# A change to a kernel

A Trainium2 kernel in Tile. Each change is traced through the code before it is run; then its result is given, and at the end why.

## The inputs

From the reference program:

~~~python
D_MODEL = 1024
BATCH = 1
SEQ = 512
DEPTH = 2
N_A_LAYERS = DEPTH // 2
N_B_LAYERS = DEPTH - N_A_LAYERS
SSM_EXPAND = 2
SSM_D_INNER = SSM_EXPAND * D_MODEL
SSM_HEAD_DIM = 64
SSM_HEADS = SSM_D_INNER // SSM_HEAD_DIM
SSM_GROUPS = 4
SSM_HEADS_PER_GROUP = SSM_HEADS // SSM_GROUPS
SSM_STATE = 128
SSM_CONV = 4
SSM_CHUNK = 128
SSM_CONV_DIM = SSM_D_INNER + 2 * SSM_GROUPS * SSM_STATE
SSM_IN_DIM = 2 * SSM_D_INNER + 2 * SSM_GROUPS * SSM_STATE + SSM_HEADS
SB_HEADS = 16
SB_HEAD_DIM = 64
SB_WIDTH = SB_HEADS * SB_HEAD_DIM
SB_BLOCK = 128
D_FF = 2816
FFN_CONV = 3
PLE_DIM = 256
NORM_EPS = 1e-6
SSM_NORM_EPS = 1e-5
kernel_name = "yoco_mamba2_stickbreak_hybrid"
~~~

The reference program's inputs, by name, type and shape:

~~~text
x: float32 [1, 512, 1024]
p: float32 [2, 1, 512, 256]
attn_norm: float32 [2, 1024]
ffn_norm: float32 [2, 1024]
ple_norm: float32 [2, 1024]
ssm_in_proj: float32 [1, 1024, 5152]
ssm_conv_w: float32 [1, 4, 3072]
ssm_conv_b: float32 [1, 3072]
ssm_dt_bias: float32 [1, 32]
ssm_a_log: float32 [1, 32]
ssm_d: float32 [1, 32]
ssm_norm: float32 [1, 2048]
ssm_out_proj: float32 [1, 2048, 1024]
kv_norm: float32 [1024]
w_kv: float32 [1024, 2048]
w_q: float32 [1, 1024, 1024]
w_o: float32 [1, 1024, 1024]
ffn_up: float32 [2, 1024, 5632]
ffn_conv_w: float32 [2, 3, 5632]
ffn_conv_b: float32 [2, 5632]
ffn_down: float32 [2, 2816, 1024]
ple_gate: float32 [2, 1024, 1024]
ple_proj: float32 [2, 256, 1024]
final_norm: float32 [1024]
~~~

## The kernel

This version passes the check below. Parts that the changes do not touch are left out, as marked.

~~~python
from contextlib import ExitStack, nullcontext
from functools import partial
import numpy as np
import concourse.bass as bass
import concourse.tile as tile
from concourse import mybir
from concourse._compat import with_exitstack
F32 = mybir.dt.float32
F32R = mybir.dt.float32r
AF = mybir.ActivationFunctionType
ALU = mybir.AluOpType
P = 128
T = 512
NCH = 4
KD = 8
NG = 4
NHEAD = 32
PRI = 60
MASKED = -(2.0 ** 100)
def _plan():
    def full(name, kt, ms):
        return [(name, k, m) for m in ms for k in range(kt)]
    o = full("in", 8, list(range(32, 40)) + [16, 17, 18, 19, 20])
    for q in range(11):
        o += full("in", 8, [q, 21 + q])
    o += full("in", 8, range(11, 16))
    o += [("out", k, m) for m in range(3) for k in range(8)]
    o += [("out", k, m) for m in range(3) for k in range(8, 12)] + full("out", 12, [3])
    o += [("out", k, m) for m in range(4) for k in range(12, 16)]
    o += full("out", 16, range(4, 8))
    for i in "01":
        o += full("up" + i, 8, [f for j in range(22) for f in (j, 22 + j)])
        o += full("dn" + i, 22, range(8))
        o += full("pp" + i, 2, range(8))
        o += full("pg" + i, 8, range(8))
        if i == "0":
            o += full("q", 8, [0]) + full("k", 8, [0]) + full("v", 8, [0])
            o += full("q", 8, [1])
            for p in range(8):
                if p < 7:
                    o += full("k", 8, [p + 1]) + full("v", 8, [p + 1])
                if p < 6:
                    o += full("q", 8, [p + 2])
            o += full("o", 6, range(3)) + [("o", 6, m) for m in range(3)] + full("o", 7, [3, 4, 5])
            o += [("o", 7, m) for m in range(6)] + full("o", 8, [6, 7])
    assert len(o) % 8 == 0
    return o
PLAN = _plan()
NUNIT = len(PLAN) // 8
PRM = {}
_o = 0
for _n, _w in (
    ("fn0", 8), ("pn0", 8), ("an1", 8), ("fn1", 8), ("pn1", 8), ("kvn", 8), ("fin", 8),
    ("scw", 96), ("scb", 24), ("fcw0", 132), ("fcb0", 44), ("fcw1", 132), ("fcb1", 44),
    ("snw", 16), ("dsk", 16), ("dtb", 32), ("alog", 32),
):
    PRM[_n] = (_o, _o + _w)
    _o += _w
NPRM = _o
class Weights:
    def __init__(self, nc, pool, src, ahead=2):
        self.nc, self.pool, self.src, self.ahead = nc, pool, src, ahead
        self.units, self.made, self.pos, self.gains = {}, 0, 0, {}
    def make(self, u, between=None):
        nc = self.nc
        raw = self.pool.tile([P, 8, P], F32, tag="raw", name="raw", bufs=3)
        cuts = 2 if u < 1 else 1
        parts = [slice(c * 8 // cuts, (c + 1) * 8 // cuts) for c in range(cuts)]
        for c, part in enumerate(parts):
            nc.sync.dma_start(
                out=raw[:, part].rearrange("p k m -> p (k m)"),
# ... lines 72 to 80 left out
        hi = self.pool.tile([P, 8, P], F32R, tag="whi", name="whi", bufs=3)
        lo = self.pool.tile([P, 8, P], F32R, tag="wlo", name="wlo", bufs=3)
        for c, part in enumerate(parts):
            e = nc.gpsimd if name == "in" and (u == 0 and c or 2 < u and (u < 16 or u % 2)) else nc.vector
            nc.scalar.copy(out=hi[:, part], in_=raw[:, part])
            e.tensor_tensor(out=lo[:, part], in0=raw[:, part], in1=hi[:, part].bitcast(F32), op=ALU.subtract)
        self.units[u] = (hi, lo)
    def next(self, what):
        assert PLAN[self.pos] == what, (PLAN[self.pos], what)
        u, i = divmod(self.pos, 8)
        while self.made < min(NUNIT, u + 1 + self.ahead):
            self.make(self.made)
            self.made += 1
        self.pos += 1
        hi, lo = self.units[u]
        return hi[:, i], lo[:, i]
@with_exitstack
def tile_yoco(ctx: ExitStack, tc: tile.TileContext, xT, pT, prm, cst, csb, wdt, wts, out, dbg=None):
    nc = tc.nc
    V, G, A, PE = nc.vector, nc.gpsimd, nc.scalar, nc.tensor
    const = ctx.enter_context(tc.tile_pool(name="const", bufs=1))
    wp = ctx.enter_context(tc.tile_pool(name="wp", bufs=3))
    sb = ctx.enter_context(tc.tile_pool(name="sb", bufs=1))
    dram = ctx.enter_context(tc.tile_pool(name="dram", bufs=1, space=bass.MemoryType.DRAM))
    ps = ctx.enter_context(tc.tile_pool(name="ps", bufs=1, space=bass.MemoryType.PSUM))
    ctx.enter_context(tc.manual_schedule(engines={mybir.EngineType.PE}))
    def H(dt=F32, shape=(P, T), name="h"):
        return sb.tile(list(shape), dt, tag="H", name=name, bufs=44)
    def S(tag, bufs, dt=F32, name=None):
        return sb.tile([P, T], dt, tag=tag, name=name or tag, bufs=bufs)
    def acc_bank(name="acc"):
        return ps.tile([P, T], F32, tag="acc", name=name, bufs=3)
    def aux_bank(name="aux"):
        return ps.tile([P, T], F32, tag="aux", name=name, bufs=5)
    wg = const.tile([P, KD + KD * NHEAD], F32, name="wg")
    nc.sync.dma_start(out=wg, in_=wdt)
    ga, wd = wg[:, 0:KD], wg[:, KD:].rearrange("p (k m) -> p k m", k=KD)
    wdr = const.tile([P, KD, 2 * NHEAD], F32R, name="wdr")
    A.copy(out=wdr[:, :, 0:NHEAD], in_=wd)
    V.tensor_tensor(
        out=wdr[:, :, NHEAD:], in0=wd, in1=wdr[:, :, 0:NHEAD].bitcast(F32), op=ALU.subtract
    )
    xt, xl = [], iter(range(KD))
    def load_x():
        for _ in range(KD // 2):
            x_k = sb.tile([P, T], F32, tag="X", name="x_k", bufs=8)
            nc.sync.dma_start(out=x_k, in_=xT[:, next(xl)])
            xt.append(x_k)
    wt = Weights(nc, wp, wts)
    wt.make(0, load_x)
    wt.made = 1
    pm = const.tile([P, NPRM], F32, name="pm")
    ct = const.tile([P, 288], F32, name="ct")
    ident, tri, id2 = ct[:, 0:128], ct[:, 128:256], ct[:, 256:288]
    onesr = const.tile([P, P], F32R, name="onesr")
    ones = onesr.bitcast(F32)
    mhalf = const.tile([P, 4], F32, name="mhalf")
    G.memset(mhalf, -0.5)
    def par(n):
        return pm[:, PRM[n][0]:PRM[n][1]]
    hi_act = [None]
    def split(src, gain=None, hi_eng="a", lo_eng="v", hi=None, lo=None):
        hi = hi or H(F32R, name="hi")
        lo = lo or H(F32R, name="lo")
        if gain is None:
            (A.copy if hi_eng == "a" else V.tensor_copy)(out=hi, in_=src)
            (V if lo_eng == "v" else G).tensor_tensor(out=lo, in0=src, in1=hi.bitcast(F32), op=ALU.subtract)
        else:
            if hi_eng == "a":
                hi_act[0] = A.activation(out=hi, in_=src, func=AF.Identity, scale=gain)
            else:
                V.tensor_scalar(out=hi, in0=src, scalar1=gain, scalar2=None, op0=ALU.mult)
            V.scalar_tensor_tensor(
                out=lo, in0=src, scalar=gain, in1=hi.bitcast(F32), op0=ALU.mult, op1=ALU.subtract
            )
        return hi, lo
    def product(acc, name, m, ks, rhs, start=True, stop=True, hooks=None):
        ks = list(ks)
        for n, k in enumerate(ks):
            if hooks and n in hooks:
                hooks[n]()
            wh, wl = wt.next((name, k, m))
            xh, xl = rhs[k]
            PE.matmul(acc, lhsT=wl, rhs=xh, start=start and n == 0, stop=False)
            PE.matmul(acc, lhsT=wh, rhs=xl, start=False, stop=False)
            PE.matmul(acc, lhsT=wh, rhs=xh, start=False, stop=stop and n == len(ks) - 1)
    class Norm:
        def __init__(self, n, eps, kt, late=False):
            self.n, self.eps, self.kt, self.k, self.r = n, eps, kt, 0, None
            self.late, self.acc = late, S("acc_sq", 1)
        def add(self, src, cuts=1):
            last = self.k == self.kt - 1
            t = self.acc if self.k == 0 else S("sq", 2)
            for c in range(cuts):
                cs = slice(c * T // cuts, (c + 1) * T // cuts)
                A.activation(out=t[:, cs], in_=src[:, cs], func=AF.Square)
            self.sq = t
            if self.k and not (last and self.late):
                G.tensor_tensor(out=self.acc, in0=self.acc, in1=t, op=ALU.add)
            self.k += 1
        def sums(self):
            pt = aux_bank("nsum")
            for n, a in enumerate([self.acc, self.sq] if self.late else [self.acc]):
                for c in range(NCH):
                    PE.matmul(
                        pt[:, c:c + 1], lhsT=a[:, c * P:(c + 1) * P], rhs=ones[:, 0:1],
                        start=n == 0 and c == 0, stop=n == int(self.late) and c == NCH - 1, skip_group_check=True,
                    )
            with tc.high_priority(offset=100):
                self.scales(pt)
        def scales(self, pt):
            ms = const.tile([P, NCH], F32, tag="ms", name="ms", bufs=2)
            V.tensor_scalar(
                out=ms, in0=pt[:, 0:NCH], scalar1=1.0 / self.n, scalar2=self.eps, op0=ALU.mult, op1=ALU.add
            )
            G.tensor_tensor(out=ms, in0=ms, in1=mhalf, op=ALU.pow)
            cut = [slice(c * P, (c + 1) * P) for c in range(NCH)]
            if self.late:
                self.dg = [S("dg", 2)]
                for c, cs in enumerate(cut):
                    if c % 2:
                        A.activation(out=self.dg[0][:, cs], in_=ident, func=AF.Identity, scale=ms[:, c:c + 1])
                    else:
                        V.tensor_scalar(
                            out=self.dg[0][:, cs], in0=ident, scalar1=ms[:, c:c + 1], scalar2=None, op0=ALU.mult
                        )
                return
            hi, lo = self.dg = S("dg", 2, F32R), S("dg", 2, F32R)
            for c, cs in enumerate(cut):
                V.tensor_scalar(out=hi[:, cs], in0=ident, scalar1=ms[:, c:c + 1], scalar2=None, op0=ALU.mult)
                V.scalar_tensor_tensor(
                    out=lo[:, cs], in0=ident, scalar=ms[:, c:c + 1], in1=hi[:, cs].bitcast(F32),
                    op0=ALU.mult, op1=ALU.subtract,
                )
        def spread(self):
            self.pr = aux_bank("nspr")
            for n, a in enumerate(self.dg):
                PE.matmul(
                    self.pr, lhsT=ones if self.late else onesr, rhs=a, start=n == 0, stop=n == len(self.dg) - 1
                )
            self.r = S("r", 2)
            A.copy(out=self.r, in_=self.pr)
    def residual(k, acc, norm, gain):
        V.tensor_tensor(out=xt[k], in0=acc, in1=xt[k], op=ALU.add)
        r = split(xt[k], gain)
        norm.add(xt[k])
        return r
    LO = [slice(0, 64), slice(64, 128)]
    n0 = Norm(1024, 1e-6, KD)
    xg = []
    for k in range(KD):
        xg.append(split(xt[k], ga[:, k:k + 1], hi_eng="va"[k % 2]))
    last_hi = hi_act[0]
    dt_ps = aux_bank()
    b0 = acc_bank()
    for k in range(KD):
        for i in range(2):
            PE.matmul(
                dt_ps[0:64], lhsT=wdr[:, k], rhs=xg[k][i], start=k == 0 and i == 0, stop=k == KD - 1 and i == 1,
            )
        product(b0, "in", 32, [k], xg, start=k == 0, stop=k == KD - 1)
    for k in range(KD):
        with tc.issue_after(last_hi.ins) if k > 2 else nullcontext():
            n0.add(xt[k])
    nc.sync.dma_start(out=ct, in_=cst)
    nc.sync.dma_start(out=pm, in_=prm)
    V.tensor_scalar(out=onesr, in0=ident, scalar1=0.0, scalar2=1.0, op0=ALU.mult, op1=ALU.add)
    for a in (par("scw"), par("scb")):
        V.tensor_scalar(out=a, in0=a, scalar1=0.5, scalar2=None, op0=ALU.mult)
# ... lines 250 to 252 left out
        V.tensor_scalar(out=cw, in0=cw, scalar1=0.5, scalar2=None, op0=ALU.mult)
        V.tensor_scalar(out=cb, in0=cb, scalar1=0.5, scalar2=None, op0=ALU.mult)
    def conv(acc, r, w, b, taps, f):
        t = S("t", 2)
        V.tensor_tensor(out=t, in0=acc, in1=r, op=ALU.mult)
# ... lines 258 to 266 left out
        return c
    def xbc_ps(f, hooks=None):
        acc = acc_bank()
        product(acc, "in", 16 + f, range(KD), xg, hooks=hooks)
        return acc
    def xbc(f, acc=None):
        acc = acc or xbc_ps(f)
        with tc.high_priority(offset=PRI):
            return silu_conv(f, acc)
    def silu_conv(f, acc):
        c = conv(acc, n0.r, par("scw"), par("scb"), 4, f)
        th = S("th", 1)
        A.activation(out=th, in_=c, func=AF.Tanh)
        o = H(name="xbc") if f < 16 else sb.tile([P, T], F32, tag="X", name="bc", bufs=8)
        V.scalar_tensor_tensor(out=o, in0=th, scalar=1.0, in1=c, op0=ALU.add, op1=ALU.mult)
        return o
# ... lines 283 to 285 left out
    with tc.high_priority(offset=200):
        V.tensor_tensor(out=dtr[0:64], in0=dt_ps[0:64], in1=n0.r[0:64], op=ALU.mult)
    bT = [xbc(16, b0), xbc(17, b1), xbc(18, b2)]
    tok = H(shape=(P, 4, P), name="tok")
    dt, acs, dst, esum = (tok[:, i] for i in range(4))
# ... lines 291 to 294 left out
    def dt_part1():
        pt = aux_bank()
        for c in range(NCH):
            PE.matmul(
                pt[:, c * 32:(c + 1) * 32], lhsT=dtr[0:64, c * P:(c + 1) * P], rhs=id2[0:64], start=True, stop=True
            )
        with tc.high_priority(offset=400):
            dt_chain(pt)
# ... lines 303 to 307 left out
        V.tensor_scalar(out=mx, in0=xd, scalar1=0.0, scalar2=None, op0=ALU.max)
        V.scalar_tensor_tensor(out=u, in0=mx, scalar=-2.0, in1=xd, op0=ALU.mult, op1=ALU.add)
        A.activation(out=u, in_=u, func=AF.Exp)
        V.tensor_scalar(out=sx, in0=u, scalar1=2.0, scalar2=None, op0=ALU.add)
        V.reciprocal(out=sx, in_=sx)
        V.tensor_tensor(out=sx, in0=sx, in1=u, op=ALU.mult)
        V.tensor_tensor(out=s2, in0=sx, in1=sx, op=ALU.mult)
        V.tensor_scalar(out=q_, in0=s2, scalar1=1.0 / 15, scalar2=None, op0=ALU.mult)
        for k in (13, 11, 9, 7, 5, 3):
            V.scalar_tensor_tensor(out=q_, in0=q_, scalar=1.0 / k, in1=s2, op0=ALU.add, op1=ALU.mult)
        V.scalar_tensor_tensor(out=q_, in0=q_, scalar=1.0, in1=sx, op0=ALU.add, op1=ALU.mult)
        V.scalar_tensor_tensor(out=dt, in0=q_, scalar=2.0, in1=mx, op0=ALU.mult, op1=ALU.add)
        A.activation(out=ea[:, 0:NHEAD], in_=par("alog"), func=AF.Exp)
# ... lines 321 to 324 left out
    def dt_part2():
        pa = aux_bank()
        PE.matmul(pa[:, 0:P], lhsT=tri, rhs=adt, start=True, stop=True)
        PE.matmul(pa[:, P:2 * P], lhsT=ones, rhs=adt, start=True, stop=True)
        V.tensor_copy(out=acs, in_=pa[:, 0:P])
        V.tensor_tensor(out=dst, in0=pa[:, P:2 * P], in1=acs, op=ALU.subtract)
        A.activation(out=dst, in_=dst, func=AF.Exp)
        A.activation(out=esum, in_=pa[:, P:2 * P], func=AF.Exp)
    rows = dram.tile([NHEAD, T], F32, name="rows")
    def dt_part3():
        pr = aux_bank()
        for c in range(NCH):
            PE.transpose(out=pr[0:NHEAD, c * P:(c + 1) * P], in_=acs[:, c * 32:(c + 1) * 32], identity=ident)
        rs = S("t", 2, name="rs")
        V.tensor_copy(out=rs[0:NHEAD], in_=pr[0:NHEAD])
        nc.sync.dma_start(out=rows, in_=rs[0:NHEAD])
    bT.append(xbc(19, xbc_ps(19, hooks={3: dt_part1})))
    cT = [xbc(20), xbc(21), xbc(22, xbc_ps(22, hooks={6: dt_part2})), xbc(23, xbc_ps(23, hooks={4: dt_part3}))]
    def heads(a, g):
        return lambda c: a[:, c * 32 + g * 8:c * 32 + g * 8 + 8].unsqueeze(2).to_broadcast([P, 8, 64])
    def v8(a):
        return a.rearrange("p (h d) -> p h d", h=8)
    xs = {}
    GRP, ROWS, PAIR = {}, {}, {}
# ... lines 349 to 362 left out
        A.copy(out=btok[:, 0:3 * P], in_=pb[:, 0:3 * P])
        GRP[g] = dict(cb=cb, btok=btok, xr=[], xrd=[], prev=[None])
    def grp_x(g, c):
        px = aux_bank("px")
        for j in range(4):
            PE.transpose(out=px[:, j * P:(j + 1) * P], in_=xs[4 * g + j][:, c * P:(c + 1) * P], identity=ident)
        x_c = H(name="xr")
        with tc.high_priority(offset=150):
            V.tensor_tensor(out=v8(x_c), in0=v8(px), in1=heads(dt, g)(c), op=ALU.mult)
            GRP[g]["xr"].append(x_c)
            if c < NCH - 1:
                xd_c = H(name="xrd")
                G.tensor_tensor(out=v8(xd_c), in0=v8(x_c), in1=heads(dst, g)(c), op=ALU.mult)
                GRP[g]["xrd"].append(xd_c)
    def grp_s(g, c):
        G_ = GRP[g]
        pst = aux_bank("pst")
        PE.matmul(pst, lhsT=G_["btok"][:, c * P:(c + 1) * P], rhs=G_["xrd"][c], start=True, stop=True)
        st = H(name="st")
        if c == 0:
            A.copy(out=st, in_=pst)
        else:
            G.tensor_tensor(out=v8(st), in0=v8(G_["prev"][c]), in1=heads(esum, g)(c), op=ALU.mult)
            V.tensor_tensor(out=st, in0=pst, in1=st, op=ALU.add)
        G_["prev"].append(st)
    def load_rows(q):
        ROWS[q] = []
        for h in (2 * q, 2 * q + 1):
            d = S("d", 6)
            nc.sync.dma_start(out=d, in_=rows[h:h + 1].to_broadcast([P, T]))
            ROWS[q].append(d)
# ... lines 394 to 411 left out
    def pair_b(q, sz):
# ... lines 413 to 415 left out
        py = aux_bank("py")
# ... lines 417 to 426 left out
        V.tensor_tensor(out=e[:, P:], in0=po[:, P:], in1=e[:, P:], op=ALU.mult)
# ... lines 428 to 431 left out
        G.tensor_tensor(out=y[:, P:], in0=y[:, P:], in1=e[:, P:], op=ALU.add)
        V.scalar_tensor_tensor(out=y, in0=sz, scalar=0.5, in1=y, op0=ALU.mult, op1=ALU.mult)
        return y
    def z_tile(q, hooks=None):
        acc = acc_bank()
        product(acc, "in", q, range(KD), xg, hooks=hooks)
        t = S("t", 2)
        V.tensor_tensor(out=t, in0=acc, in1=n0.r, op=ALU.mult)
        th = S("th", 1)
        A.activation(out=th, in_=t, func=AF.Tanh, scale=0.5)
        o = H(name="sz")
        V.scalar_tensor_tensor(out=o, in0=th, scalar=1.0, in1=t, op0=ALU.add, op1=ALU.mult)
        return o
    gn = [None] * 16
    gts, gnorm = {}, {}
    def grp_norm(g):
        for j in range(4):
            f = 4 * g + j
            V.scalar_tensor_tensor(
                out=gts[f], in0=gts[f], scalar=par("snw")[:, f:f + 1], in1=gnorm[g].r, op0=ALU.mult, op1=ALU.mult
            )
            if dbg:
                dbg("g", f, gts[f])
            gn[f] = split(gts[f], hi=S("ot", 8, F32R) if f < 8 else None)
# ... lines 456 to 465 left out
    accs = []
    nrm = Norm(1024, 1e-6, KD)
    for q in range(16):
# ... lines 469 to 471 left out
        if 0 < q < 15:
            load_rows(q + 1)
        hk = {7: gnorm[g - 1].spread} if j == 1 and g else None
        if q == 0:
            hk = {n: partial(grp_x, 0, c) for c, n in enumerate((4, 5, 6, 7))}
        if q < 11:
            szs[q] = z_tile(q, hooks=hk)
        elif q < 13:
            szs[2 * q - 11] = z_tile(2 * q - 11)
        elif q == 13:
            szs[15] = z_tile(15, hooks=hk)
        else:
            accs.append(acc_bank())
            product(accs[-1], "out", q - 13, range(8), gn, stop=False)
        if j == 1 and g:
            grp_norm(g - 1)
        if j == 0 and g:
            grp_s(g, 0)
        if q < 15:
            pair_a(q + 1)
        if j == 0:
            if g:
                grp_s(g, 1)
        if j == 1 and g < 3:
            grp_a(g + 1)
        hx = {3: partial(grp_s, g, 2)} if j == 0 else None
        if q == 0:
            hx = {n: partial(grp_s, 0, c) for c, n in enumerate((3, 5, 7))}
        if j == 3 and g < 3:
            hx = {n: partial(grp_x, g + 1, c) for c, n in enumerate((3, 5, 6, 7))}
        if q < 11:
            xs[q + 5] = xbc(q + 5, xbc_ps(q + 5, hooks=hx))
        elif q < 13:
            szs[2 * q - 10] = z_tile(2 * q - 10, hooks=hx)
        if j == 0 and g:
            gnorm[g - 1].sums()
        gts[q] = pair_b(q, szs.pop(q))
        gnorm[g].add(gts[q])
        if q == 13:
            accs.append(acc_bank())
            product(accs[-1], "out", 0, range(8), gn, stop=False)
    for k in range(KD):
        xt[k] = sb.tile([P, T], F32, tag="X", name="x_k", bufs=8)
        nc.sync.dma_start(out=xt[k], in_=xT[:, k])
    product(accs[0], "out", 0, range(8, 12), gn, start=False, stop=False)
    product(accs[1], "out", 1, range(8, 12), gn, start=False, stop=False)
    product(accs[2], "out", 2, range(8, 12), gn, start=False, stop=False, hooks={0: gnorm[3].sums})
    accs.append(aux_bank("acc3"))
    product(accs[3], "out", 3, range(12), gn, stop=False, hooks={2: gnorm[3].spread})
    grp_norm(3)
    xg = []
    def res_out(m, acc):
        xg.append(residual(m, acc, nrm, par("fn0")[:, m:m + 1]))
        if dbg:
            dbg("x1", m, xt[m])
    for m in range(4):
        product(accs[m], "out", m, range(12, 16), gn, start=False)
        res_out(m, accs[m])
    for m in range(4, KD):
        acc = acc_bank()
        product(acc, "out", m, range(16), gn)
        res_out(m, acc)
    def layer_tail(i, xg, nrm, nrm_next, next_split):
        h, cs, wait = [], [], []
        def glu(acc, f):
            cs.append(conv(acc, nrm.r, par(f"fcw{i}"), par(f"fcb{i}"), 3, f))
            if f % 2:
                c0, c1 = cs[-2:]
                th = S("th", 1)
                A.activation(out=th, in_=c0, func=AF.Tanh)
                V.scalar_tensor_tensor(out=th, in0=th, scalar=1.0, in1=c0, op0=ALU.add, op1=ALU.mult)
                hf = S("d", 6, name="hf")
                G.tensor_tensor(out=hf, in0=th, in1=c1, op=ALU.mult)
                h.append(split(hf))
        for f in range(44):
            acc = acc_bank()
            m = f // 2 + 22 * (f % 2)
            product(acc, f"up{i}", m, range(KD), xg, hooks={0: {7: nrm.sums}, 1: {6: nrm.spread}}.get(f))
            wait.append((acc, f))
            if f >= 1:
# ... lines 552 to 556 left out
        for k in range(2):
            p_k = S("e", 3, name="p_k") if k else S("t", 2, name="p_k")
            nc.sync.dma_start(out=p_k, in_=pT[i][:, k])
            hi, lo = S("d", 6, F32R, name="ph"), S("d", 6, F32R, name="pl")
            A.copy(out=hi, in_=p_k)
            V.tensor_tensor(out=lo, in0=p_k, in1=hi.bitcast(F32), op=ALU.subtract)
            pk.append((hi, lo))
        xg = []
        for m in range(KD):
            acc = acc_bank()
            product(acc, f"dn{i}", m, range(22), h)
            xg.append(residual(m, acc, nrm, par(f"pn{i}")[:, m:m + 1]))
            if dbg:
                dbg(f"xf{i}", m, xt[m])
        pp = []
        for m in range(KD):
            acc = acc_bank()
            product(acc, f"pp{i}", m, range(2), pk)
            pp_m = H(name="pp")
            A.copy(out=pp_m, in_=acc)
            pp.append(pp_m)
        nrm.sums()
        res = []
        for m in range(KD):
            acc = acc_bank()
            product(acc, f"pg{i}", m, range(KD), xg, hooks={6: nrm.spread} if m == 0 else None)
            t = S("t", 2)
            cuts = 1 if next_split or m < KD - 1 else 2
            for c in range(cuts):
                cs = slice(c * T // cuts, (c + 1) * T // cuts)
                V.tensor_tensor(out=t[:, cs], in0=acc[:, cs], in1=nrm.r[:, cs], op=ALU.mult)
                A.activation(out=t[:, cs], in_=t[:, cs], func=AF.Tanh, scale=0.5)
            for c in range(cuts):
                cs = slice(c * T // cuts, (c + 1) * T // cuts)
                V.scalar_tensor_tensor(
                    out=t[:, cs], in0=t[:, cs], scalar=1.0, in1=pp[m][:, cs], op0=ALU.add, op1=ALU.mult
                )
                V.scalar_tensor_tensor(
                    out=xt[m][:, cs], in0=t[:, cs], scalar=0.5, in1=xt[m][:, cs], op0=ALU.mult, op1=ALU.add
                )
            if next_split:
                res.append(split(xt[m]))
            nrm_next.add(xt[m], cuts)
            if not next_split:
                res.append(H(name="xo"))
                A.activation(out=res[m], in_=xt[m], func=AF.Identity, scale=par("fin")[:, m:m + 1])
            if dbg:
                dbg(f"xp{i}", m, xt[m])
        return res
    n_kv = Norm(1024, 1e-6, KD)
    wt.gains = {"q": par("an1"), "k": par("kvn"), "v": par("kvn")}
    xg = layer_tail(0, xg, nrm, n_kv, True)
    cbt = S("d", 6, name="cbt")
    nc.sync.dma_start(out=cbt, in_=csb)
    cr = H(F32R, name="cr")
    A.copy(out=cr, in_=cbt)
    ntri, nones, mask = cr[:, 0:128], cr[:, 128:256], cr[:, 256:512]
    identr = const.tile([P, P], F32R, name="identr")
    A.copy(out=identr, in_=ident)
    qs, ks, vs = {}, {}, {}
    def proj(name, m, hooks=None):
        acc = acc_bank()
        product(acc, name, m, range(KD), xg, hooks=hooks)
        return acc
    def q_split(p, acc):
        t = S("t", 2)
        V.scalar_tensor_tensor(out=t, in0=acc, scalar=0.125, in1=n_kv.r, op0=ALU.mult, op1=ALU.mult)
        qs[p] = []
        for i in range(2):
            me, ot = LO[i], LO[1 - i]
            qh, ql = H(F32R, name="qh"), H(F32R, name="ql")
            V.tensor_copy(out=qh[me], in_=t[me])
            V.tensor_copy(out=qh[ot], in_=t[me])
            V.tensor_tensor(out=ql[me], in0=t[me], in1=qh[me].bitcast(F32), op=ALU.subtract)
            V.tensor_copy(out=ql[ot], in_=ql[me].bitcast(F32))
            qs[p].append((qh, ql))
    def k_split(p, acc):
        t = S("t", 2)
        V.tensor_tensor(out=t, in0=acc, in1=n_kv.r, op=ALU.mult)
        ks[p] = []
        for i in range(2):
            me, ot = LO[i], LO[1 - i]
            kk = H(F32R, name="kk")
            V.tensor_copy(out=kk[me], in_=t[me])
            V.tensor_tensor(out=kk[ot], in0=t[me], in1=kk[me].bitcast(F32), op=ALU.subtract)
            ks[p].append(kk)
    def v_evac(p, acc):
        t = S("t", 2, name="v")
        V.tensor_tensor(out=t, in0=acc, in1=n_kv.r, op=ALU.mult)
        vs[p] = t
    def v_split(p):
        t = vs[p]
        pv = acc_bank("pv")
        for c in range(NCH):
            PE.transpose(out=pv[:, c * P:(c + 1) * P], in_=t[:, c * P:(c + 1) * P], identity=ident)
        pv4 = pv.rearrange("p (c i d) -> p c i d", c=NCH, i=2)
        vs[p] = []
        for i in range(2):
            vv = H(F32R, shape=(P, NCH, 2, 64), name="vv")
            A.copy(out=vv[:, :, 0], in_=pv4[:, :, i])
            V.tensor_tensor(out=vv[:, :, 1], in0=pv4[:, :, i], in1=vv[:, :, 0].bitcast(F32), op=ALU.subtract)
            vs[p].append(vv)
    PARTS = [[(0, 2, 0), (1, 2, 256)], [(0, 3, 0), (0, 1, 128)], [(1, 3, 0), (1, 1, 128)], [(0, 0, 0)], [(1, 0, 0)]]
    def scores(p, parts):
        z = aux_bank("z")
        for n, (i, b, c0) in enumerate(parts):
            w = T - b * P
            for m in range(2):
                PE.matmul(
                    z[:, c0:c0 + w], lhsT=ks[p][i][:, b * P:(b + 1) * P], rhs=qs[p][i][m][:, b * P:],
                    start=n == 0 and m == 0, stop=False, skip_group_check=True,
                )
        cols = [c0 for _, _, c0 in parts]
        if len(cols) == 1:
            PE.matmul(z[:, 0:P], lhsT=identr, rhs=mask[:, 0:P], start=False, stop=True, skip_group_check=True)
        else:
            zz = z.rearrange("p (a b) -> p a b", b=cols[1])[:, 0:2, 0:P]
            PE.matmul(
                zz, lhsT=identr, rhs=mask.rearrange("p (a b) -> p a b", b=P),
                start=False, stop=True, skip_group_check=True,
            )
        return z
    def att_a(p):
        zs, es, sp = [], [], []
        for n, parts in enumerate(PARTS):
            z = scores(p, parts)
            e = S("d", 6, name="e") if n < 3 else S("c", 3, name="e")
            A.activation(out=e, in_=z, func=AF.Abs)
            last = A.activation(out=e, in_=e, func=AF.Exp, scale=-1.0)
            zs.append(z)
            es.append(e)
        with tc.issue_after(last.ins):
            for z, e in zip(zs, es):
                ln = A.activation(out=e, in_=e, func=AF.Ln, bias=1.0)
        for z, e in zip(zs, es):
            V.scalar_tensor_tensor(out=e, in0=z, scalar=0.0, in1=e, op0=ALU.max, op1=ALU.add)
            hi, lo = H(F32R, name="sh"), H(F32R, name="sl")
            V.tensor_copy(out=hi, in_=e)
            G.tensor_tensor(out=lo, in0=e, in1=hi.bitcast(F32), op=ALU.subtract)
            sp.append((hi, lo))
        return zs, sp, ln
    def att_b(p, zs, sp, ln):
        s2, sa, sc = sp[0], sp[1], sp[2]
        more = {
            1: [(384, 512, sa, 0), (256, 512, s2, 0)],
            0: [(128, 256, sa, 0), (384, 512, sc, 0)],
            2: [(384, 512, sc, 0), (256, 512, s2, 256)],
            3: [(128, 512, sa, 128), (256, 512, s2, 0), (384, 512, sa, 0)],
            4: [(128, 512, sc, 128), (256, 512, s2, 256), (384, 512, sc, 0)],
        }
        ws = {}
        for n in (1, 0, 2, 3, 4):
            z = zs[n]
            mm = [(z, ntri, s_) for s_ in sp[n]]
            for c0, c1, t_, f0 in more[n]:
                mm += [(z[:, c0:c1], nones, s_[:, f0:f0 + c1 - c0]) for s_ in t_]
            for k, (o_, l_, r_) in enumerate(mm):
                PE.matmul(o_, lhsT=l_, rhs=r_, start=False, stop=k == len(mm) - 1, skip_group_check=True)
            w = S("c", 3, name="w")
            with tc.issue_after(ln.ins):
                A.activation(out=w, in_=z, func=AF.Exp)
            hi, lo = H(F32R, name="wh"), H(F32R, name="wl")
            V.tensor_copy(out=hi, in_=w)
            (V if n > 2 else G).tensor_tensor(out=lo, in0=w, in1=hi.bitcast(F32), op=ALU.subtract)
            ws[n] = (hi, lo)
        return ws
    o_t = []
    def att_c(p, ws, bank=acc_bank):
        ot = S("e", 3)
        for i in range(2):
            po = bank("pav")
            mm = []
            for b, t_, f0 in ((0, ws[3 + i], 0), (1, ws[1 + i], 128), (2, ws[0], i * 256), (3, ws[1 + i], 0)):
                mm += [(po[:, b * P:], vs[p][i][:, b], s_[:, f0:f0 + T - b * P]) for s_ in t_]
            for n, (o_, l_, r_) in enumerate(mm):
                PE.matmul(
                    o_, lhsT=l_.rearrange("p a d -> p (a d)"), rhs=r_, start=n == 0, stop=n == len(mm) - 1,
                )
            tp = S("th", 1, name="tp")
            with tc.high_priority(offset=300):
                A.copy(out=tp[0:64], in_=po[64:128])
                V.tensor_tensor(out=ot[LO[i]], in0=po[0:64], in1=tp[0:64], op=ALU.add)
        if dbg:
            dbg("o", p, ot)
        o_t.append(split(ot, hi_eng="v", lo_eng="g" if p < 7 else "v", lo=S("ot", 8, F32R)))
    qa = proj("q", 0)
    ka = proj("k", 0, hooks={2: n_kv.sums})
    va = proj("v", 0, hooks={1: n_kv.spread})
    q_split(0, qa)
    k_split(0, ka)
    v_evac(0, va)
    qa = proj("q", 1)
    v_split(0)
    q_split(1, qa)
    ws = None
    for p in range(8):
        zz = att_a(p)
        if p:
            att_c(p - 1, ws)
        if p < 7:
            kp = proj("k", p + 1)
            with tc.high_priority(offset=200):
                k_split(p + 1, kp)
            vp = proj("v", p + 1)
            with tc.high_priority(offset=200):
                v_evac(p + 1, vp)
        if p == 7:
            for m in (1, 2):
                accs.append(acc_bank())
                product(accs[m], "o", m, range(6), o_t, stop=False)
        ws = att_b(p, *zz)
        if p < 7:
            v_split(p + 1)
        if p < 6:
            q_split(p + 2, proj("q", p + 2))
        if p == 6:
            accs = [acc_bank()]
            product(accs[0], "o", 0, range(6), o_t, stop=False)
    for m in range(3):
        product(accs[m], "o", m, [6], o_t, start=False, stop=False)
    for m in (3, 4):
        accs.append(aux_bank("acc_o"))
        product(accs[m], "o", m, range(7), o_t, stop=False)
    att_c(7, ws, aux_bank)
    accs.append(aux_bank("acc_o"))
    product(accs[5], "o", 5, range(7), o_t, stop=False)
    nrm = Norm(1024, 1e-6, KD)
    xg = []
    for m in range(KD):
        if m < 6:
            acc = accs[m]
            product(acc, "o", m, [7], o_t, start=False)
        else:
            acc = acc_bank()
            product(acc, "o", m, range(KD), o_t)
        xg.append(residual(m, acc, nrm, par("fn1")[:, m:m + 1]))
        if dbg:
            dbg("x4", m, xt[m])
    n_f = Norm(1024, 1e-6, KD, late=True)
    xo = layer_tail(1, xg, nrm, n_f, False)
    n_f.sums()
    n_f.spread()
    for k in range(KD):
        g = k in (1, 4, 6)
        (G if g else V).tensor_tensor(out=xo[k], in0=xo[k], in1=n_f.r if g else n_f.pr, op=ALU.mult)
        nc.sync.dma_start(out=out[:, k], in_=xo[k])
def _feat(v):
    return np.ascontiguousarray(v.reshape(-1, P, *v.shape[1:]).swapaxes(0, 1)).reshape(P, -1)
def _layout(i):
    a = {k: np.asarray(v) for k, v in i.items()}
    d = {}
    d["xT"] = np.ascontiguousarray(a["x"][0].T.reshape(KD, P, T).transpose(1, 0, 2))
    d["pT"] = np.ascontiguousarray(a["p"][:, 0].transpose(0, 2, 1).reshape(2, 2, P, T).transpose(0, 2, 1, 3))
    up_order = [o for j in range(22) for o in (j, 22 + j)]
    cols = []
    for l in range(2):
        cols += [_feat(a["attn_norm"][l])] if l else []
        cols += [_feat(a["ffn_norm"][l]), _feat(a["ple_norm"][l])]
    cols += [_feat(a["kv_norm"]), _feat(a["final_norm"])]
    cols += [_feat(a["ssm_conv_w"][0].T), _feat(a["ssm_conv_b"][0])]
    for l in range(2):
        cw = a["ffn_conv_w"][l].T.reshape(44, P, 3)[up_order].reshape(-1, 3)
        cb = a["ffn_conv_b"][l].reshape(44, P)[up_order].reshape(-1)
        cols += [_feat(cw), _feat(cb)]
    cols += [_feat(a["ssm_norm"][0]), _feat(np.repeat(a["ssm_d"][0], 64))]
    cols += [np.broadcast_to(a["ssm_dt_bias"][0], (P, 32)), np.broadcast_to(a["ssm_a_log"][0], (P, 32))]
    d["prm"] = np.ascontiguousarray(np.concatenate(cols, axis=1))
    r = np.arange(P)
    ident = np.eye(P, dtype=np.float32)
    tri = (r[:, None] <= r[None, :]).astype(np.float32)
    id2 = ((r[:, None] % 32 == np.arange(32)[None, :]) & (r[:, None] < 64)).astype(np.float32)
    d["cst"] = np.concatenate([ident, tri, id2], axis=1)
    ntri = -(r[:, None] >= r[None, :]).astype(np.float32)
    mask = np.where(r[:, None] >= r[None, :], np.float32(MASKED), np.float32(0.0)).astype(np.float32)
    d["csb"] = np.concatenate([ntri, -np.ones((P, P), np.float32), mask, mask], axis=1)
    w = a["ssm_in_proj"][0]
    d["wdt"] = np.concatenate([_feat(a["attn_norm"][0]), _feat(w[:, 5120:])], axis=1)
# ... lines 834 to 841 left out
    wts = np.empty((NUNIT, P, 8, P), np.float32)
    for n, (name, k, m) in enumerate(PLAN):
        wts[n // 8, :, n % 8] = mats[name][k * P:(k + 1) * P, m * P:(m + 1) * P]
    d["wts"] = wts.reshape(NUNIT, P, 8 * P)
    return d
_ORDER = ["xT", "pT", "prm", "cst", "csb", "wdt", "wts"]
def kernel(**inputs):
    import concourse.bacc as _bacc
    import concourse.tile as _tile
    from concourse.bass_utils import run_bass_kernel_spmd as _run
    lay = _layout(inputs)
    nc = _bacc.Bacc("TRN2", target_bir_lowering=False, num_devices=1)
    arrays, args = {}, []
    for name in _ORDER:
        arrays[f"in_{name}"] = lay[name]
        args.append(nc.dram_tensor(f"in_{name}", lay[name].shape, F32, kind="ExternalInput").ap())
    args.append(nc.dram_tensor("out_0", (P, KD, T), F32, kind="ExternalOutput").ap())
    with _tile.TileContext(nc) as tc:
        tile_yoco(tc, *args)
    r = _run(nc, [arrays], core_ids=[0])
    got = np.asarray(r.results[0]["out_0"])
    return np.ascontiguousarray(got.transpose(2, 1, 0).reshape(1, T, KD * P))
~~~

## The check

Each version is built for the chip and then run in the instruction-level simulator with its race detector on. The run must end, and the outputs must be finite and agree with the reference within bounds. A version can fail by a data race, a semaphore race, a deadlock, NaN or inf, wrong values, a read of memory that it has not written, or a refusal by the build. The simulator fills memory that was never written with NaN and refuses most reads of bytes that still belong to an earlier tile. Tile gives a tile its slot at its first write; tiles of one tag take their slots in the order in which the code first writes them, while other ready work may be reordered; a deadlock over slots is found when the kernel is built. The race detector takes semaphore waits and drains, with what follows from them, as order. Queue order serves between TensorE's matmuls and transposes, except in the row-tile case below; on another engine it does not order a compute instruction's write after an earlier compute instruction's read, whatever the distance. It also counts as data races, when nothing orders them, two engines on one PSUM bank and 32-partition quadrant, reads included; two matmuls from different row tiles of one tiling mode into one bank and quadrant; and two Pool instructions in which different Q7 cores both read or both write the same 16 partitions, the cores being counted from each operand's start partition. A wait on an engine's compute instruction covers its earlier compute instructions. Most reads of SBUF or PSUM bytes last written under another tensor's name are refused, padding included.

## Change 1, to the kernel above

~~~diff
--- before.py
+++ after.py
@@ -34,14 +34,9 @@
         o += full("pp" + i, 2, range(8))
         o += full("pg" + i, 8, range(8))
         if i == "0":
-            o += full("q", 8, [0]) + full("k", 8, [0]) + full("v", 8, [0])
-            o += full("q", 8, [1])
             for p in range(8):
-                if p < 7:
-                    o += full("k", 8, [p + 1]) + full("v", 8, [p + 1])
-                if p < 6:
-                    o += full("q", 8, [p + 2])
-            o += full("o", 6, range(3)) + [("o", 6, m) for m in range(3)] + full("o", 7, [3, 4, 5])
+                o += full("k", 8, [p]) + full("v", 8, [p]) + full("q", 8, [p])
+            o += full("o", 6, range(2)) + [("o", 6, m) for m in range(2)] + full("o", 7, [2, 3, 4, 5])
             o += [("o", 7, m) for m in range(6)] + full("o", 8, [6, 7])
     assert len(o) % 8 == 0
     return o
@@ -102,16 +97,30 @@
     wp = ctx.enter_context(tc.tile_pool(name="wp", bufs=3))
     sb = ctx.enter_context(tc.tile_pool(name="sb", bufs=1))
     dram = ctx.enter_context(tc.tile_pool(name="dram", bufs=1, space=bass.MemoryType.DRAM))
-    ps = ctx.enter_context(tc.tile_pool(name="ps", bufs=1, space=bass.MemoryType.PSUM))
+    banks = [ExitStack()]
+    def psum(name):
+        banks[0].close()
+        banks[0] = ExitStack()
+        banks.append(
+            banks[0].enter_context(
+                tc.tile_pool(name=name, bufs=1, space=bass.MemoryType.PSUM, reuse_waits="tile")
+            )
+        )
+        n_acc = 2 if name == "ps_att" else 3
+        banks[1:] = [banks[-1], n_acc, {"ps_att": 4}.get(name, 5)]
+    psum("ps")
+    ctx.callback(lambda: banks[0].close())
     ctx.enter_context(tc.manual_schedule(engines={mybir.EngineType.PE}))
     def H(dt=F32, shape=(P, T), name="h"):
         return sb.tile(list(shape), dt, tag="H", name=name, bufs=44)
     def S(tag, bufs, dt=F32, name=None):
         return sb.tile([P, T], dt, tag=tag, name=name or tag, bufs=bufs)
     def acc_bank(name="acc"):
-        return ps.tile([P, T], F32, tag="acc", name=name, bufs=3)
+        return banks[1].tile([P, T], F32, tag="acc", name=name, bufs=banks[2])
     def aux_bank(name="aux"):
-        return ps.tile([P, T], F32, tag="aux", name=name, bufs=5)
+        return banks[1].tile([P, T], F32, tag="aux", name=name, bufs=banks[3])
+    def two_banks(name):
+        return banks[1].tile([P, 2, T], F32, tag="two", name=name, bufs=1)
     wg = const.tile([P, KD + KD * NHEAD], F32, name="wg")
     nc.sync.dma_start(out=wg, in_=wdt)
     ga, wd = wg[:, 0:KD], wg[:, KD:].rearrange("p (k m) -> p k m", k=KD)
@@ -606,6 +615,7 @@
     n_kv = Norm(1024, 1e-6, KD)
     wt.gains = {"q": par("an1"), "k": par("kvn"), "v": par("kvn")}
     xg = layer_tail(0, xg, nrm, n_kv, True)
+    psum("ps_att")
     cbt = S("d", 6, name="cbt")
     nc.sync.dma_start(out=cbt, in_=csb)
     cr = H(F32R, name="cr")
@@ -618,28 +628,10 @@
         acc = acc_bank()
         product(acc, name, m, range(KD), xg, hooks=hooks)
         return acc
-    def q_split(p, acc):
+    def qk_split(dst, p, acc, scale):
         t = S("t", 2)
-        V.scalar_tensor_tensor(out=t, in0=acc, scalar=0.125, in1=n_kv.r, op0=ALU.mult, op1=ALU.mult)
-        qs[p] = []
-        for i in range(2):
-            me, ot = LO[i], LO[1 - i]
-            qh, ql = H(F32R, name="qh"), H(F32R, name="ql")
-            V.tensor_copy(out=qh[me], in_=t[me])
-            V.tensor_copy(out=qh[ot], in_=t[me])
-            V.tensor_tensor(out=ql[me], in0=t[me], in1=qh[me].bitcast(F32), op=ALU.subtract)
-            V.tensor_copy(out=ql[ot], in_=ql[me].bitcast(F32))
-            qs[p].append((qh, ql))
-    def k_split(p, acc):
-        t = S("t", 2)
-        V.tensor_tensor(out=t, in0=acc, in1=n_kv.r, op=ALU.mult)
-        ks[p] = []
-        for i in range(2):
-            me, ot = LO[i], LO[1 - i]
-            kk = H(F32R, name="kk")
-            V.tensor_copy(out=kk[me], in_=t[me])
-            V.tensor_tensor(out=kk[ot], in0=t[me], in1=kk[me].bitcast(F32), op=ALU.subtract)
-            ks[p].append(kk)
+        V.scalar_tensor_tensor(out=t, in0=acc, scalar=scale, in1=n_kv.r, op0=ALU.mult, op1=ALU.mult)
+        dst[p] = split(t)
     def v_evac(p, acc):
         t = S("t", 2, name="v")
         V.tensor_tensor(out=t, in0=acc, in1=n_kv.r, op=ALU.mult)
@@ -657,43 +649,61 @@
             V.tensor_tensor(out=vv[:, :, 1], in0=pv4[:, :, i], in1=vv[:, :, 0].bitcast(F32), op=ALU.subtract)
             vs[p].append(vv)
     PARTS = [[(0, 2, 0), (1, 2, 256)], [(0, 3, 0), (0, 1, 128)], [(1, 3, 0), (1, 1, 128)], [(0, 0, 0)], [(1, 0, 0)]]
-    def scores(p, parts):
-        z = aux_bank("z")
-        for n, (i, b, c0) in enumerate(parts):
-            w = T - b * P
-            for m in range(2):
+    TURNS = [(0, 1, 3), (2, 0, 4)]
+    def scores(p):
+        two = two_banks("z")
+        zs = [two[:, :, 0:256]] + [aux_bank("z") for _ in range(4)]
+        ones_by = {}
+        for n, parts in enumerate(PARTS):
+            if n == 0:
+                for i in range(2):
+                    PE.matmul(two[:, i, 0:P], lhsT=identr, rhs=mask[:, 0:P], start=True, stop=False, skip_group_check=True)
+                    ones_by[n, i] = two[:, i]
+            elif n < 3:
+                z = zs[n]
                 PE.matmul(
-                    z[:, c0:c0 + w], lhsT=ks[p][i][:, b * P:(b + 1) * P], rhs=qs[p][i][m][:, b * P:],
-                    start=n == 0 and m == 0, stop=False, skip_group_check=True,
+                    z.rearrange("p (a b) -> p a b", b=P)[:, 0:2], lhsT=identr,
+                    rhs=mask.rearrange("p (a b) -> p a b", b=P), start=True, stop=False, skip_group_check=True,
                 )
-        cols = [c0 for _, _, c0 in parts]
-        if len(cols) == 1:
-            PE.matmul(z[:, 0:P], lhsT=identr, rhs=mask[:, 0:P], start=False, stop=True, skip_group_check=True)
-        else:
-            zz = z.rearrange("p (a b) -> p a b", b=cols[1])[:, 0:2, 0:P]
+            else:
+                PE.matmul(zs[n][:, 0:P], lhsT=identr, rhs=mask[:, 0:P], start=True, stop=False, skip_group_check=True)
+        todo = []
+        for i in range(2):
+            at = 0
+            for n in TURNS[i]:
+                own = [(b, c0 if n else 0) for h, b, c0 in PARTS[n] if h == i]
+                for m, (km, qm) in enumerate(((0, 0), (0, 1), (1, 0))):
+                    for b, c0 in own:
+                        w = T - b * P
+                        todo.append((at, i, n, km, qm, b, c0, w, m == 2))
+                        at += w
+        for at, i, n, km, qm, b, c0, w, last in sorted(todo):
             PE.matmul(
-                zz, lhsT=identr, rhs=mask.rearrange("p (a b) -> p a b", b=P),
-                start=False, stop=True, skip_group_check=True,
-            )
-        return z
+                ones_by.get((n, i), zs[n])[:, c0:c0 + w], lhsT=ks[p][km][LO[i], b * P:(b + 1) * P],
+                rhs=qs[p][qm][LO[i], b * P:], start=False, stop=last, skip_group_check=True,
+            )
+        return zs
+    def like(n, t):
+        return t.rearrange("p (a b) -> p a b", a=2) if n == 0 else t
     def att_a(p):
-        zs, es, sp = [], [], []
-        for n, parts in enumerate(PARTS):
-            z = scores(p, parts)
-            e = S("d", 6, name="e") if n < 3 else S("c", 3, name="e")
-            A.activation(out=e, in_=z, func=AF.Abs)
+        es, sp = {}, {}
+        zs = scores(p)
+        for n in (2, 0, 1, 3, 4):
+            e = es[n] = S("d", 6, name="e") if n < 3 else S("c", 3, name="e")
+            A.activation(out=like(n, e), in_=zs[n], func=AF.Abs)
             last = A.activation(out=e, in_=e, func=AF.Exp, scale=-1.0)
-            zs.append(z)
-            es.append(e)
         with tc.issue_after(last.ins):
-            for z, e in zip(zs, es):
-                ln = A.activation(out=e, in_=e, func=AF.Ln, bias=1.0)
-        for z, e in zip(zs, es):
-            V.scalar_tensor_tensor(out=e, in0=z, scalar=0.0, in1=e, op0=ALU.max, op1=ALU.add)
+            for n in (2, 0, 1, 3, 4):
+                ln = A.activation(out=es[n], in_=es[n], func=AF.Ln, bias=1.0)
+        for n in (2, 0, 1, 3, 4):
+            e = es[n]
+            V.scalar_tensor_tensor(
+                out=like(n, e), in0=zs[n], scalar=0.0, in1=like(n, e), op0=ALU.max, op1=ALU.add
+            )
             hi, lo = H(F32R, name="sh"), H(F32R, name="sl")
             V.tensor_copy(out=hi, in_=e)
             G.tensor_tensor(out=lo, in0=e, in1=hi.bitcast(F32), op=ALU.subtract)
-            sp.append((hi, lo))
+            sp[n] = (hi, lo)
         return zs, sp, ln
     def att_b(p, zs, sp, ln):
         s2, sa, sc = sp[0], sp[1], sp[2]
@@ -707,17 +717,23 @@
         ws = {}
         for n in (1, 0, 2, 3, 4):
             z = zs[n]
-            mm = [(z, ntri, s_) for s_ in sp[n]]
-            for c0, c1, t_, f0 in more[n]:
-                mm += [(z[:, c0:c1], nones, s_[:, f0:f0 + c1 - c0]) for s_ in t_]
+            if n:
+                mm = [(z, ntri, s_) for s_ in sp[n]]
+                for c0, c1, t_, f0 in more[n]:
+                    mm += [(z[:, c0:c1], nones, s_[:, f0:f0 + c1 - c0]) for s_ in t_]
+            else:
+                mm = [(z[:, i], ntri, s_[:, i * 256:(i + 1) * 256]) for s_ in sp[n] for i in range(2)]
+                for c0, c1, t_, f0 in more[n]:
+                    i, c = divmod(c0, 256)
+                    mm += [(z[:, i, c:c + c1 - c0], nones, s_[:, f0:f0 + c1 - c0]) for s_ in t_]
             for k, (o_, l_, r_) in enumerate(mm):
                 PE.matmul(o_, lhsT=l_, rhs=r_, start=False, stop=k == len(mm) - 1, skip_group_check=True)
             w = S("c", 3, name="w")
             with tc.issue_after(ln.ins):
-                A.activation(out=w, in_=z, func=AF.Exp)
+                A.activation(out=like(n, w), in_=z, func=AF.Exp)
             hi, lo = H(F32R, name="wh"), H(F32R, name="wl")
-            V.tensor_copy(out=hi, in_=w)
-            (V if n > 2 else G).tensor_tensor(out=lo, in0=w, in1=hi.bitcast(F32), op=ALU.subtract)
+            A.copy(out=hi, in_=w)
+            V.tensor_tensor(out=lo, in0=w, in1=hi.bitcast(F32), op=ALU.subtract)
             ws[n] = (hi, lo)
         return ws
     o_t = []
@@ -738,48 +754,44 @@
                 V.tensor_tensor(out=ot[LO[i]], in0=po[0:64], in1=tp[0:64], op=ALU.add)
         if dbg:
             dbg("o", p, ot)
-        o_t.append(split(ot, hi_eng="v", lo_eng="g" if p < 7 else "v", lo=S("ot", 8, F32R)))
-    qa = proj("q", 0)
-    ka = proj("k", 0, hooks={2: n_kv.sums})
-    va = proj("v", 0, hooks={1: n_kv.spread})
-    q_split(0, qa)
-    k_split(0, ka)
+        o_t.append(split(ot, lo=S("ot", 8, F32R)))
+    ka = proj("k", 0)
+    va = proj("v", 0, hooks={2: n_kv.sums})
+    qa = proj("q", 0, hooks={1: n_kv.spread})
+    qk_split(ks, 0, ka, 1.0)
     v_evac(0, va)
-    qa = proj("q", 1)
+    qk_split(qs, 0, qa, 0.125)
     v_split(0)
-    q_split(1, qa)
     ws = None
     for p in range(8):
         zz = att_a(p)
+        if p < 7:
+            ka = proj("k", p + 1)
+            with tc.high_priority(offset=200):
+                qk_split(ks, p + 1, ka, 1.0)
         if p:
             att_c(p - 1, ws)
         if p < 7:
-            kp = proj("k", p + 1)
+            va = proj("v", p + 1)
             with tc.high_priority(offset=200):
-                k_split(p + 1, kp)
-            vp = proj("v", p + 1)
+                v_evac(p + 1, va)
+            qa = proj("q", p + 1, hooks={5: partial(v_split, p + 1)})
             with tc.high_priority(offset=200):
-                v_evac(p + 1, vp)
-        if p == 7:
-            for m in (1, 2):
+                qk_split(qs, p + 1, qa, 0.125)
+        else:
+            accs = []
+            for m in range(2):
                 accs.append(acc_bank())
                 product(accs[m], "o", m, range(6), o_t, stop=False)
         ws = att_b(p, *zz)
-        if p < 7:
-            v_split(p + 1)
-        if p < 6:
-            q_split(p + 2, proj("q", p + 2))
-        if p == 6:
-            accs = [acc_bank()]
-            product(accs[0], "o", 0, range(6), o_t, stop=False)
-    for m in range(3):
+    for m in range(2):
         product(accs[m], "o", m, [6], o_t, start=False, stop=False)
-    for m in (3, 4):
-        accs.append(aux_bank("acc_o"))
+    two = two_banks("acc_o")
+    for m in range(2, 6):
+        accs.append(aux_bank("acc_o") if m < 4 else two[:, m - 4])
         product(accs[m], "o", m, range(7), o_t, stop=False)
-    att_c(7, ws, aux_bank)
-    accs.append(aux_bank("acc_o"))
-    product(accs[5], "o", 5, range(7), o_t, stop=False)
+        if m == 4:
+            att_c(7, ws, aux_bank)
     nrm = Norm(1024, 1e-6, KD)
     xg = []
     for m in range(KD):
@@ -792,6 +804,7 @@
         xg.append(residual(m, acc, nrm, par("fn1")[:, m:m + 1]))
         if dbg:
             dbg("x4", m, xt[m])
+    psum("ps_end")
     n_f = Norm(1024, 1e-6, KD, late=True)
     xo = layer_tail(1, xg, nrm, n_f, False)
     n_f.sums()
~~~

### Trace

1. Diff, in order.
   - `_plan`: attention order becomes k, v, q per p. The "o" pieces change to `range(2)`, then k = 6 for two m, then `full("o", 7, [2, 3, 4, 5])`.
   - PSUM: `psum(name)` closes one pool and opens another with `reuse_waits="tile"`. Tag "acc" gets `banks[2]` slots, "aux" gets `banks[3]`, and a new tag "two" ([P, 2, T]) gets 1.
   - `psum("ps_att")` after `layer_tail(0, ...)`.
   - `q_split` and `k_split` become `qk_split`, a plain hi/lo split into two H tiles.
   - `scores`: masks go first with `start=True`, then K = 64 products on `LO[i]` in an interleaved order.
   - `att_a`, `att_b`: `like()` views for part 0; hi copies in `att_b` move to ScalarE and lo subtractions to VectorE.
   - `att_c`: the `o_t` split engines change.
   - Opening projections: k, v, q, with `n_kv.sums` hooked in v and `n_kv.spread` hooked in q.
   - Loop reorder; the `accs` tail uses "two"; `psum("ps_end")` before the last `layer_tail`.

2. Plan against calls. Head phase: k0, v0, q0, then k, v, q for p + 1 = 1..7, which the plan lists. Tail: m = 0, 1 with `range(6)` at p = 7; then [6] for m = 0, 1; then `range(7)` for m = 2..5; then [7] for m = 0..5; then eight each for m = 6, 7. Sum of "o": 12 + 2 + 28 + 6 + 16 = 64, as before (18 + 3 + 21 + 6 + 16). The assertion in `next` holds throughout.

3. Pool bookkeeping. First call: `banks` = [stack, pool], then `banks[1:] = [banks[-1], 3, 5]`. Second call: append puts the new pool last, so the slice becomes [new pool, 2, 4]. Bank sums: 3 + 5 = 8; in "ps_att" 2 + 4 + 2 = 8, since [P, 2, T] fp32 is 4096 bytes, two 2 KiB banks. Eight exist. Is an old PSUM tile used after a switch? `nrm.pr` is copied into `nrm.r` in SBUF, and `accs` are read by `residual` before "ps_end". `n_f.pr` is made after it. No stale use appears. How `reuse_waits` works inside the builder is not printed.

4. Row tiles in `scores`. Do head 0 (partitions 0-63) and head 1 (64-127) ever write one bank? The Trainium skill's PSUM page says two TensorE writes from different row tiles of one tiling mode into one bank and quadrant raise a collision. i = 0 writes `two[:, 0]`, zs[1], zs[3]. i = 1 writes zs[2], `two[:, 1]`, zs[4]. `PARTS[1]` holds only head 0 and `PARTS[2]` only head 1. The banks are disjoint. The K = 128 mask matmuls are in another mode and precede in the queue.

5. Accumulation bits. For n = 1 the mask writes columns 0:256 with `start=True`. The b = 3 product adds on 0:128; b = 1 covers 128:512, adding on 128:256 and overwriting 256:512, where the bits are clear. For n = 0, c0 becomes 0 and w = 256, giving `two[:, i][:, 0:256]`, with 128:256 overwritten first. Each element receives hi·hi, hi·lo and lo·hi once. The sort key (at, i) is unique because every w is positive. Values match the old stacked form.

6. The opening projections. How many "acc" tiles are live before `n_kv.r` exists?
   - `ka = proj("k", 0)`: first "acc" tile in ps_att, slot 0.
   - `va = proj("v", 0, hooks={2: n_kv.sums})`: slot 1. The sums take an "aux" tile, of which there are four.
   - `qa = proj("q", 0, hooks={1: n_kv.spread})`: the third "acc" tile. With `banks[2]` = 2 it needs slot 0, so `ka` must be released.

7. Who reads `ka`? Only `qk_split(ks, 0, ka, 1.0)`, whose VectorE instruction has `in0=acc` and `in1=n_kv.r`. `n_kv.r` is written by `A.copy(out=self.r, in_=self.pr)` in `spread`, and `self.pr` by the matmuls of `spread`.

8. When are those matmuls issued? In `product`, `if hooks and n in hooks: hooks[n]()` runs at the top of trip n. Trip n = 0 has no hook and emits three matmuls into `qa`, the first of them the first write of the third tile. Trip n = 1 then calls `n_kv.spread`. `tc.manual_schedule(engines={mybir.EngineType.PE})` keeps TensorE in written order, so `spread` stands behind the first `qa` matmul.

9. Can slot 1 serve instead? `va` is read only by `v_evac(0, va)`, also with `in1=n_kv.r`, so it is held the same way. The closed chain is: first `qa` matmul → release of `ka` → VectorE read → `n_kv.r` → spread matmuls → behind the first `qa` matmul. In the old code three "acc" slots held q, k and v, with `spread` inside the third, so no slot was awaited. The new order keeps that shape and has one slot fewer.

10. Could the closing pool's banks lend a slot? "ps_att" has its own two-slot "acc" tag, and all eight banks are taken by its tags. The cycle is independent of timing.

11. The loop, briefly. From p = 0 on `n_kv.r` exists, so `ka` frees before `va` and `qa` need slots, and `pv` in the hook at 5 takes `va`'s slot after `v_evac`. H tiles before `att_b`: xg 16, cr 1, next q and k 4, vv 4, sp 10 = 35 of 44. The `ws` pairs fit for n = 1, 0, 2, 3, and all sp tiles are free after n = 4's matmuls. No second hold-up there.

12. Engines. `A.activation(out=like(0, e), in_=zs[0])` reads two banks of the same partitions, which the Trainium skill's advanced details allow for one instruction. The new `A.copy` and VectorE subtraction in `att_b` are SBUF to SBUF. `scalar_tensor_tensor` has one PSUM input. All legal.

13. Weighing. Shapes, plan, bits and row tiles hold. The third "acc" tile under two slots waits on work queued behind itself on TensorE, on every schedule. The build should find this slot cycle before any simulation, so the forecast is a deadlock at `proj("q", 0, ...)`.

Verdict before the run: it deadlocks (chance of passing: 4 in 100).

### Result

The version deadlocked.

~~~text
DeadlockException: Deadlock detected!
Tile acc_6616 (needed by I-6624, InstMatmult from kernel.py::173) is waiting for a slot of tag 'acc' (without tag= or offset=, a tile's tag is its name) of pool 'ps_att' (bufs=2); all of that tag's slots are held by acc_6534, acc_6566.
Tile whi_6762 (needed by I-6764, InstTensorCopy from kernel.py::80) is waiting for a slot of tag 'whi' (without tag= or offset=, a tile's tag is its name) of pool 'wp' (bufs=3); all of that tag's slots are held by whi_6538, whi_6570, whi_6620.
Tile raw_7026 (needed by I-7027, InstDMACopy from kernel.py::65) is waiting for a slot of tag 'raw' (without tag= or offset=, a tile's tag is its name) of pool 'wp' (bufs=3); all of that tag's slots are held by raw_6759, raw_6797, raw_6831.
If the tiles on a line above must be live at the same time, raise bufs= for their tag or give some of them another tag.
  line 872, in kernel: with _tile.TileContext(nc) as tc:
~~~

## Trying a fix

Steps 6 to 9 found this. `acc_6534` and `acc_6566` are `ka` and `va`, holding both "acc" slots of `ps_att`; `acc_6616` is `qa`. The `whi_6762` and `raw_7026` lines follow from that halt. With `ka`, `va` and `qa` all on the two "acc" slots, `n_kv.spread` has to precede the first `qa` matmul.

~~~diff
--- before.py
+++ after.py
@@ -757,7 +757,7 @@
         o_t.append(split(ot, lo=S("ot", 8, F32R)))
     ka = proj("k", 0)
-    va = proj("v", 0, hooks={2: n_kv.sums})
-    qa = proj("q", 0, hooks={1: n_kv.spread})
+    va = proj("v", 0, hooks={2: n_kv.sums, 7: n_kv.spread})
     qk_split(ks, 0, ka, 1.0)
+    qa = proj("q", 0)
     v_evac(0, va)
     qk_split(qs, 0, qa, 0.125)
~~~

`spread` now stands inside `va`, which has its slot, so `n_kv.r` and the read that frees `ka` wait on nothing in `qa`. The sums and the spread take two of four "aux" slots, and TensorE may wait at trip 7 for `scales`. Tags "t" and "H" keep their write order. The loop never needs a third live "acc" tile. What remains is a hidden fault in the unrun parts: the row tiles, the pool switch or the tight 44 H slots. Chance of passing: 77 in 100.

The patched version passed the check.

The pass bears out that `spread` inside `va` breaks the slot cycle; the patched version was not run on a chip. The patch cures the fault. It leaves five trips between `sums` and `spread` where change 1 had seven. Moving `qk_split` ahead of `qa` was not tested alone, so its need is not proven.

## Why change 1 failed

The deciding rule: TensorE work that a use of an accumulator waits for has to be written before TensorE's first write to an accumulator that needs its slot. It comes from `tc.manual_schedule(engines={mybir.EngineType.PE})`, which keeps TensorE in written order. Before the change the third opening product also held `spread` at trip 1, and was protected by the three "acc" slots of `bufs=3`.

On a chip. The build stops while the instructions are being ordered, so no program exists and nothing reaches a chip.

The trace in hindsight. The forecast of a deadlock was right. Steps 6 to 9 decided it, and step 10 excluded a spare slot.

Step 5 is false in "Values match the old stacked form": `kk` held k hi and lo, and `ql` stood in both halves, so the old form had four products, lo·lo included; the new one has three.

Step 11 is false in "= 35 of 44" for the loop: `split(ot, lo=...)` also keeps one H tile per finished p, so p = 5 has 40. Then "The `ws` pairs fit for n = 1, 0, 2, 3" fails too: two pairs reach 44. The third waits, but the matmuls for n = 3 and 4 need no `w` and free the `sp` tiles.

The pass of the patched version settles, for the check, the doubts on `reuse_waits`, row tiles and the loop's slots.

To carry over. When a change lowers a tag's slots or adds tiles to it, count the tiles written before the first one can be released, and check whether work that its release waits for sits, on an engine kept in written order, behind the first write of a tile that needs its slot.
